# A change to a kernel

A Trainium2 kernel in Tile. Each change is traced through the code before it is run; then its result is given, and at the end why.

## The inputs

From the reference program:

~~~python
D_MODEL = 1024
BATCH = 1
SEQ = 128
DEPTH = 2
DEC_BATCH = 1
DEC_SEQ = 512
PAST_LEN = 128
GRID_W = 64
N_MIXERS = 2
N_CONV_LAYERS = (DEPTH + 1) // 2
N_SSD_LAYERS = DEPTH // 2
CONV_WIDTH = 2 * D_MODEL
CONV_K = 31
SSD_INNER = 2 * D_MODEL
SSD_HEAD_DIM = 64
SSD_HEADS = SSD_INNER // SSD_HEAD_DIM
SSD_GROUPS = 4
D_STATE = 128
SSD_CONV_K = 5
CHUNK = 128
XBC_DIM = SSD_INNER + 2 * SSD_GROUPS * D_STATE
SSD_PROJ_DIM = SSD_INNER + XBC_DIM + 2 * SSD_HEADS
EPS = 1e-6
kernel_name = 'conv_ssd_hybrid_diffusion_step'
_drawn_inputs = setup_inputs
def setup_inputs(seed: int = 0) -> dict:
    key = jax.random.key(seed)
    ks = jax.random.split(key, 32)
    f32 = jnp.float32
    nc, ns = N_CONV_LAYERS, N_SSD_LAYERS
    def nrm(k, shape, s):
        return jax.random.normal(k, shape, f32) * s
    def dt_bias(k):
        dt = jnp.exp(jax.random.uniform(k, (ns, SSD_HEADS), f32, math.log(1e-3), math.log(1e-1)))
        return dt + jnp.log(-jnp.expm1(-dt))
    state_shape = (DEC_BATCH, ns, SSD_HEADS, SSD_HEAD_DIM, D_STATE)
    return {
        'x_prompt': nrm(ks[0], (BATCH, SEQ, D_MODEL), 1.0),
        'x_sample': nrm(ks[1], (DEC_BATCH, DEC_SEQ, D_MODEL), 1.0),
        'state_fwd': nrm(ks[2], state_shape, 0.5),
        'state_bwd': nrm(ks[3], state_shape, 0.5),
        'c': nrm(ks[4], (DEC_BATCH, D_MODEL), 1.0),
        'c_ctx': nrm(ks[5], (D_MODEL,), 1.0),
        'ada_w': nrm(ks[6], (DEPTH, D_MODEL, 3 * D_MODEL), 0.5 * D_MODEL ** -0.5),
        'ada_b': nrm(ks[7], (DEPTH, 3 * D_MODEL), 0.02),
        'norm_g': 1.0 + nrm(ks[8], (DEPTH, D_MODEL), 0.1),
        'conv_w_in': nrm(ks[9], (nc, D_MODEL, 3 * CONV_WIDTH), D_MODEL ** -0.5),
        'conv_b_in': nrm(ks[10], (nc, 3 * CONV_WIDTH), 0.02),
        'conv_w_dw': nrm(ks[11], (nc, CONV_K, CONV_WIDTH), CONV_K ** -0.5),
        'conv_b_dw': nrm(ks[12], (nc, CONV_WIDTH), 0.02),
        'conv_ln_g': 1.0 + nrm(ks[13], (nc, CONV_WIDTH), 0.1),
        'conv_ln_b': nrm(ks[14], (nc, CONV_WIDTH), 0.02),
        'conv_w_out': nrm(ks[15], (nc, CONV_WIDTH, D_MODEL), CONV_WIDTH ** -0.5),
        'ssd_w_in': nrm(ks[16], (ns, D_MODEL, SSD_PROJ_DIM), D_MODEL ** -0.5),
        'ssd_w_conv': nrm(ks[17], (ns, SSD_CONV_K, XBC_DIM), SSD_CONV_K ** -0.5),
        'ssd_b_conv': nrm(ks[18], (ns, XBC_DIM), 0.02),
        'ssd_dt_bias_f': dt_bias(ks[19]),
        'ssd_dt_bias_b': dt_bias(ks[20]),
        'ssd_a_log_f': jnp.log(jax.random.uniform(ks[21], (ns, SSD_HEADS), f32, 1.0, 16.0)),
        'ssd_a_log_b': jnp.log(jax.random.uniform(ks[22], (ns, SSD_HEADS), f32, 1.0, 16.0)),
        'ssd_d': 1.0 + nrm(ks[23], (ns, SSD_HEADS), 0.1),
        'ssd_norm_g': 1.0 + nrm(ks[24], (ns, SSD_INNER), 0.1),
        'ssd_w_out': nrm(ks[25], (ns, SSD_INNER, D_MODEL), SSD_INNER ** -0.5),
        'final_norm_g': 1.0 + nrm(ks[26], (D_MODEL,), 0.1),
    }
def setup_inputs(seed=0):
    import zlib
    import numpy as np
    out = dict(_drawn_inputs(seed))
    spreads = {}
    factors = {'conv_b_in': 8.0, 'conv_b_dw': 6.715, 'conv_ln_b': 8.0, 'ssd_d': 5.682}
    for name, (base, spread) in spreads.items():
        noise = np.random.default_rng([zlib.crc32(name.encode()), seed]).standard_normal(out[name].shape)
        drawn = base * np.exp(spread * noise) if base else spread * noise
        out[name] = jnp.asarray(drawn.astype(out[name].dtype))
    for name, factor in factors.items():
        out[name] = (out[name] * factor).astype(out[name].dtype)
    return out
~~~

## The kernel

This version passes the check below. Parts that the changes do not touch are left out, as marked.

~~~python
from contextlib import ExitStack
import concourse.bass as bass
import concourse.tile as tile
from concourse import mybir
from concourse._compat import with_exitstack
F32 = mybir.dt.float32
F32R = mybir.dt.float32r
I32 = mybir.dt.int32
AF = mybir.ActivationFunctionType
ALU = mybir.AluOpType
P = 128
NT = 640
NP = 128
HN = 320
KD = 8
EPS = 1e-6
CK = 31
NH = 32
NG = 4
PW = 642
_C = {}
# ... lines 22 to 34 left out
def trunk(ctx: ExitStack, tc: tile.TileContext, a: dict):
    nc = tc.nc
    PSUM = bass.MemoryType.PSUM
    gp = ctx.enter_context(tc.tile_pool(name="gp", bufs=1))
    dr = ctx.enter_context(tc.tile_pool(name="dr", bufs=1, space=bass.MemoryType.DRAM))
    V, S, G, T = nc.vector, nc.scalar, nc.gpsimd, nc.tensor
# ... lines 41 to 43 left out
    def c(name, i=0, n=1):
        o = _C[name][0] + i
        if o >= NCST:
            return cst0[0][:, o - NCST : o - NCST + n]
        return cst[:, o : o + n]
    eye = c("eye", 0, 128)
    ones = gp.tile([P, P], F32, name="ones")
    V.memset(ones, 1.0)
    junk = gp.tile([P, 1], F32, name="junk1")
    epsb = gp.tile([P, 1], F32, name="epsb")
# ... lines 54 to 56 left out
        x.append(gp.tile([P, NT], F32, name=f"x{k}"))
    def split_w(src, n, sub, pool=gp, bufs=(2, 3, 3)):
        wf = pool.tile([P, 1024], F32, tag="wf", bufs=bufs[0], name="wf")
        nc.sync.dma_start(out=wf[:, :n], in_=src)
        wh = pool.tile([P, 1024], F32R, tag="wh", bufs=bufs[1], name="wh")
        S.copy(out=wh[:, :n], in_=wf[:, :n])
        wl = pool.tile([P, 1024], F32R, tag="wl", bufs=bufs[2], name="wl")
        sub.tensor_sub(out=wl[:, :n], in0=wf[:, :n], in1=wh[:, :n].bitcast(F32))
        return wh, wl
# ... lines 66 to 69 left out
    S.activation(out=scz[:, :, 0:2], in_=c("cond", 0, 16).rearrange("p (k c) -> p k c", c=2), func=AF.Silu)
    S.activation(out=junk, in_=scz[:, 0, 0:1], func=AF.Sqrt, scale=0.0, bias=epsb)
# ... lines 72 to 77 left out
        ws = []
# ... lines 79 to 83 left out
    def ada_products(ws, ps, busy=None):
# ... lines 85 to 91 left out
        S.copy(out=row, in_=ps[:, 0:256])
# ... lines 93 to 96 left out
    def ada_bias(l, b, ps, act=False):
# ... lines 98 to 102 left out
    def ada_block(l, b, ws, ps, busy=None):
# ... lines 104 to 107 left out
        S.activation(out=gsc[l][:, k, :], in_=mod[l][:, k, 1], func=AF.Identity, scale=c(f"ng{l}", k), bias=c(f"ng{l}", k))
    EVEN = ((0, HN, 0), (HN, NT, 0))
    ODD = ((0, 384, 0), (384, NT, 128))
    def dense(ps, wh, wl, wcol, hi, lo, first, last, banks=EVEN):
        ws, wls = wh[:, wcol : wcol + 128], wl[:, wcol : wcol + 128]
# ... lines 113 to 115 left out
    def dense_all(ps, wh, wl, tiles, wofs, banks=EVEN):
        nk = len(tiles)
        for b, (t0, t1, at) in enumerate(banks):
            for k, (hi, lo) in enumerate(tiles):
                ws, wls = wh[:, wofs[k] : wofs[k] + 128], wl[:, wofs[k] : wofs[k] + 128]
                for n, (w, t) in enumerate(((ws, hi), (ws, lo), (wls, hi))):
                    T.matmul(ps[:, b, at : at + t1 - t0], lhsT=w, rhs=t[:, t0:t1], start=k == 0 and n == 0, stop=k == nk - 1 and n == 2)
    SEGS = ((0, slice(0, 64)), (1, slice(64, HN)))
    def halves(t):
        return t.rearrange("p (b n) -> p b n", b=2)
    def gated_residual(l, m, ps):
        for cd, sl in SEGS:
            xv = halves(x[m])[:, :, sl]
            V.scalar_tensor_tensor(out=xv, in0=ps[:, :, sl], scalar=gain(l, m, cd), in1=xv, op0=ALU.mult, op1=ALU.add)
    FIVE = tuple((ch * 128, 128) for ch in range(5))
    def column_sums(ps, tiles, parts=FIVE):
        for i, (t0, nt) in enumerate(parts):
# ... lines 133 to 135 left out
    def spread(ps, col, parts=FIVE):
        for i, (t0, nt) in enumerate(parts):
            last = T.matmul(ps[:, t0 : t0 + nt], lhsT=col[0:nt, i : i + 1].broadcast_to([nt, P]), rhs=eye[0:nt, 0:nt], start=True, stop=True)
        return ps[:, 0 : parts[-1][0] + parts[-1][1]], last
    QN = 160
# ... lines 141 to 145 left out
        S.activation(out=r, in_=ps, func=AF.Sqrt, scale=1.0 / n, bias=epsb)
        V.reciprocal(out=r, in_=r)
# ... lines 148 to 152 left out
    def hbuf(name, dt=F32R):
        return gp.tile([P, NT], dt, tag="hT", bufs=16, name=name)
    def modulate(l, k, t, o, sub=V, act=False):
        hi, lo = hbuf("h_hi"), hbuf("h_lo")
        for cd, sl in SEGS:
# ... lines 158 to 165 left out
        sub.tensor_sub(out=lo, in0=o, in1=hi.bitcast(F32))
        return hi, lo
    def keep_order(begun):
        prev = {}
        for ins in nc.cur_bb.bb.instructions[begun:]:
            e = str(ins.engine)
            if e in prev:
                tc.add_manual_dep(ins, prev[e], mybir.DependencyInfo(mybir.DependencyClass.NoSync, mybir.DependencyReason.DATA), reason="order")
# ... lines 174 to 178 left out
    def mm(name):
        return pp.tile([P, 2, 512], F32, tag="mm", bufs=2, name=name)
    tm_ctx = ctx.enter_context(ExitStack())
    tmp = tm_ctx.enter_context(tc.tile_pool(name="tm", bufs=1))
    cst0.append(tmp.tile([P, NCST0], F32, name="cst0"))
    px_ctx = ExitStack()
    px = px_ctx.enter_context(tc.tile_pool(name="xps", bufs=1, space=PSUM))
    with tc.tile_pool(name="sp", bufs=1) as sp, tc.tile_pool(name="sps", bufs=1, space=PSUM) as sps:
        def stt(name):
            return sp.tile([P, NT], F32, tag="st", bufs=11, name=name)
# ... lines 189 to 201 left out
        with tc.high_priority(offset=1000):
            for k in range(KD):
                sq = stt("rms_sq")
# ... lines 205 to 209 left out
        S.activation(out=junk, in_=rs0[:, 0:1], func=AF.Sigmoid)
# ... lines 211 to 223 left out
    with tc.tile_pool(name="l0", bufs=1) as lp:
        def cs(name, dt=F32):
            return lp.tile([P, NT], dt, tag="cs", bufs=32, name=name)
# ... lines 227 to 230 left out
        order = [1]
# ... lines 232 to 238 left out
        def in_tile(mt):
            while len(ahead) < 2 and order:
                m = order.pop(0)
                ahead.append((m, split_w(a["w_in1"][m], 1024, G)))
            m, (wh, wl) = ahead.pop(0)
            assert m == mt
            ps = mm(f"u{mt}_")
            dense_all(ps, wh, wl, h, [k * 128 for k in range(KD)])
            return ps
# ... lines 248 to 263 left out
        def rows(t):
            return t.rearrange("p (r w) -> p r w", w=64)
        def conv(items, npool, final=False):
            order = sorted((t for t in range(CK) if t != 15), key=lambda t: -abs(t - 15))
# ... lines 268 to 273 left out
            for tap in taps:
                d = tap - 15
                lo, hi = max(0, -d), min(64, 64 - d)
                for (i, v), acc in zip(items, accs):
                    V.scalar_tensor_tensor(out=rows(acc)[:, :, lo:hi], in0=rows(v)[:, :, lo + d : hi + d], scalar=w_dw(i, tap), in1=rows(acc)[:, :, lo:hi], op0=ALU.mult, op1=ALU.add)
            for (i, v), acc in zip(items, accs):
# ... lines 280 to 285 left out
                ea = e[:, :, :]
# ... lines 287 to 296 left out
                for tap in late:
                    d = tap - 15
                    lo, hi = max(0, -d), min(64, 64 - d)
# ... lines 300 to 310 left out
        def ln_sums(i, ps):
            sq = tmp.tile([P, NT], F32, tag="tm", bufs=2, name="sq")
# ... lines 313 to 320 left out
        def side(i):
            ps = mm("side")
            row = None
            if loaded:
                l, b, ws = loaded.pop(0)
# ... lines 326 to 337 left out
        def gated(i):
# ... lines 339 to 342 left out
            bias = turned(sd, psa)
            item = gate(i, sg, psa)
            bias()
            return item
        def z_tile(j):
            ps = in_tile(32 + j)
            sz[j] = cs(f"sz{j}")
            S.activation(out=halves(sz[j]), in_=ps[:, :, 0:HN], func=AF.Silu, bias=c("b_in", 32 + j))
# ... lines 351 to 383 left out
        for i in range(LAG, 16):
            sq = tmp.tile([P, NT], F32, tag="tm", bufs=2, name="sq")
# ... lines 386 to 393 left out
        def then(ins):
            if todo:
                tc.add_manual_dep(ins.ins, todo[-1].ins.name, mybir.DependencyInfo(mybir.DependencyClass.NoSync, mybir.DependencyReason.DATA), reason="order")
            todo.append(ins)
        with tc.high_priority(offset=1000):
            V.tensor_add(out=ssum, in0=ssum, in1=pst[:, :, 0:QN])
            mq, rq = mr[:, 0], mr[:, 1]
# ... lines 401 to 415 left out
        yh, yl, scaled = [], [], []
# ... lines 417 to 422 left out
        def gate_z(i):
            then(V.tensor_mul(out=sz[i], in0=scaled[i], in1=sz[i]))
            hi = cs("y_hi", F32R) if i < 9 else hbuf("y_hi")
            S.copy(out=hi, in_=sz[i])
            lo = cs("y_lo", F32R)
# ... lines 428 to 439 left out
        S.activation(out=junk, in_=yh[15][:, 0:1].bitcast(F32), func=AF.Sqrt, scale=0.0, bias=epsb)
# ... lines 441 to 444 left out
        sqs = []
        for pi, (m0, nm) in enumerate(((0, 2), (2, 4), (6, 2))):
# ... lines 447 to 449 left out
            for kp in range(8):
                wh, wl = w_next()
# ... lines 452 to 454 left out
            for j in range(nm):
                m = m0 + j
                gated_residual(0, m, pss[j])
                sq = cs("rms_sq")
                S.activation(out=sq, in_=x[m], func=AF.Square)
                if m == 0:
                    acc = sq
                elif m < 6:
                    V.tensor_add(out=acc, in0=acc, in1=sq)
                else:
                    sqs.append(sq)
        wfirst = [split_w(w, 1024, V) for w in (a["w_dt"], a["w_xbc"][0], a["w_xbc"][1])]
        pgs = []
        def gates(n):
            for _ in range(n):
                if not pgs or len(pgs[-1][1]) == 2:
                    pgs.append((mo("ada"), []))
                l, b, ws = loaded.pop(0)
                pgs[-1][1].append((l, b, ada_products(ws, pgs[-1][0][:, len(pgs[-1][1]), :])))
        rps = mm("rps")
        gates(2)
        quarter_sums(rps[:, 0, HN : HN + QN], acc, True, False)
        for n, sq in enumerate(sqs):
            quarter_sums(rps[:, 0, HN : HN + QN], sq, False, n == 1)
        gates(2)
        rs1 = quarter_spread(rps, quarter_rstd(rps[:, 0, HN : HN + QN], 1024, lambda name: lp.tile([P, QN], F32, name=name)))
        for ps, blocks in pgs:
            for n, (l, b, row) in enumerate(blocks):
                ada_turn(row, ps[:, n, 256:260])
                ada_bias(l, b, ps[:, n, 256:260])
        first = [mm("dt"), mm("xs"), mo("xs")]
        h = []
        xr = []
        for k in range(KD):
            xr.append(cs("xr"))
            V.tensor_mul(out=halves(xr[k]), in0=halves(x[k]), in1=rs1)
            h.append(modulate(1, k, xr[k], cs("modo"), V, k % 2 == 1))
            for ps, (wh, wl) in zip(first, wfirst):
                dense(ps, wh, wl, k * 128, *h[k], k == 0, k == 7, ODD)
    tm_ctx.close()
    ap_ctx.close()
    l1_ctx = ctx.enter_context(ExitStack())
    lp = l1_ctx.enter_context(tc.tile_pool(name="l1", bufs=1))
    if True:
        def t2k(name):
# ... lines 500 to 510 stand in the diff
            G.memset(t[:, 0:2], 0.0)
            G.memset(t[:, 130:132], 0.0)
            G.memset(t[:, 644:646], 0.0)
            up.append(t)
        nup = [0]
        def evacuate(ps):
            u = up[nup[0] % 2]
            nup[0] += 1
            S.copy(out=u[:, 2:130], in_=ps[:, 0, 0:NP])
            S.copy(out=halves(u[:, 132:644]), in_=ps[:, :, 128:384])
            return u
        msk = lp.tile([P, P], I32, name="msk")
        nc.sync.dma_start(out=msk, in_=a["msk"])
        colt = [lp.tile([P, 5, P], F32, name=f"cols{n}") for n in (1, 2)]
        cols1, cols2 = ([t[:, ch, :] for ch in range(5)] for t in colt)
        decb = lp.tile([P, P, 3], F32, name="decb")
        acd = dr.tile([P, 384], F32, name="acd")
        decd = dr.tile([P, 3], F32, name="decd")
        def at(back, ch, h):
            return 64 * back + 32 * (ch // 3) + h, ch % 3 * 128
        def tr(name):
            return lp.tile([P, NT], F32, tag="yhl", bufs=8, name=name)[:, 0:384]
        def chunks(t):
            return t.rearrange("p (c l) -> p c l", l=128)
        xr, rp, e, q, t, u, v, one = (tr(n) for n in ("xr", "rp", "e", "q", "t", "u", "v", "one"))
        G.memset(xr, 0.0)
        G.memset(one, 1.0)
        G.memset(chunks(one)[0:64, :, 0:1], 0.0)
        G.memset(chunks(one)[64:128, :, 127:128], 0.0)
        with tc.high_priority(offset=1000):
            an = lp.tile([P, 1], F32, name="an")
            S.activation(out=an, in_=c("alog"), func=AF.Exp)
            pdt = first[0]
            for r in (0, 64):
                S.activation(out=xr[r : r + 32, :], in_=pdt[r : r + 32, 0, 0:384], func=AF.Identity, bias=c("dtb")[r : r + 32, :])
                V.tensor_scalar(out=xr[r + 32 : r + 64, 0:256], in0=pdt[r + 32 : r + 64, 1, 128:384], scalar1=c("dtb")[r + 32 : r + 64, :], scalar2=None, op0=ALU.add)
        ready = {j: evacuate(first[1 + j]) for j in range(2)}
        pa_ctx.close()
        pq = ctx.enter_context(tc.tile_pool(name="l1ps", bufs=1, space=PSUM))
        def time_steps():
            V.scalar_tensor_tensor(out=e, in0=xr, scalar=-1.0, in1=xr, op0=ALU.mult, op1=ALU.min)
            S.activation(out=e, in_=e, func=AF.Exp)
            V.tensor_scalar(out=rp, in0=xr, scalar1=0.0, scalar2=None, op0=ALU.max)
            S.activation(out=v, in_=rp, func=AF.Exp, scale=-1.0)
            V.tensor_scalar(out=q, in0=e, scalar1=2.0, scalar2=None, op0=ALU.add)
            V.reciprocal(out=q, in_=q)
            V.tensor_mul(out=t, in0=e, in1=q)
            V.tensor_mul(out=t, in0=t, in1=t)
            V.tensor_scalar(out=u, in0=t, scalar1=1.0 / 17, scalar2=None, op0=ALU.mult)
            for n in (15, 13, 11, 9, 7, 5, 3):
                V.scalar_tensor_tensor(out=u, in0=u, scalar=1.0 / n, in1=t, op0=ALU.add, op1=ALU.mult)
            V.tensor_scalar(out=u, in0=u, scalar1=1.0, scalar2=2.0, op0=ALU.add, op1=ALU.mult)
            V.tensor_mul(out=q, in0=q, in1=u)
            V.tensor_mul(out=v, in0=v, in1=q)
            V.tensor_add(out=v, in0=v, in1=rp)
            S.activation(out=v, in_=v, func=AF.Ln)
            V.tensor_mul(out=e, in0=e, in1=q)
            V.tensor_add(out=e, in0=e, in1=rp)
            V.tensor_scalar(out=q, in0=e, scalar1=an, scalar2=-1.0, op0=ALU.mult, op1=ALU.mult)
            ac = rp
            V.tensor_tensor_scan(out=ac[0:64, :], data0=one[0:64, :], data1=q[0:64, :], initial=0.0, op0=ALU.mult, op1=ALU.add)
            V.tensor_tensor_scan(out=ac[64:128, ::-1], data0=one[64:128, ::-1], data1=q[64:128, ::-1], initial=0.0, op0=ALU.mult, op1=ALU.add)
            nc.sync.dma_start(out=acd, in_=ac)
            V.tensor_sub(out=chunks(t)[0:64], in0=chunks(ac)[0:64, :, 127:128].broadcast_to([64, 3, 128]), in1=chunks(ac)[0:64])
            V.tensor_sub(out=chunks(t)[64:128], in0=chunks(ac)[64:128, :, 0:1].broadcast_to([64, 3, 128]), in1=chunks(ac)[64:128])
            V.scalar_tensor_tensor(out=v, in0=xr, scalar=0.0, in1=v, op0=ALU.min, op1=ALU.add)
            V.tensor_sub(out=v, in0=ac, in1=v)
            ea = u
            S.activation(out=ea, in_=ac, func=AF.Exp)
            S.activation(out=t, in_=t, func=AF.Exp)
            V.tensor_mul(out=t, in0=t, in1=e)
            de = lp.tile([P, 3], F32, name="de")
            V.tensor_copy(out=de[0:64, :], in_=chunks(ea)[0:64, :, 127])
# ... lines 584 to 657 stand in the diff
                ch = 4 - step if back else 1 + step
                nx = ch - 1 if back else ch + 1
                ps = chunk_state(ch, back)
                st[nx] = lp.tile([P, 512], F32, tag="st", bufs=6, name="stn")
                r, col = at(back, ch, o8)
# ... lines 663 to 814 stand in the diff
            if mp < 3:
                wh, wl = split_w(a["w_out2"][3, mp], 1024, V)
                for k in range(4):
                    w[k, mp] = wh[:, k * 256 : k * 256 + 256], wl[:, k * 256 : k * 256 + 256]
                continue
            wf = gp.tile([P, 1024], F32, tag="wf", bufs=2, name="wf")
            nc.sync.dma_start(out=wf, in_=a["w_out2"][3, mp])
            for kp in range(2):
                wh, wl = hbuf("wh3")[:, 0:512], hbuf("wl3")[:, 0:512]
                S.copy(out=wh, in_=wf[:, kp * 512 : kp * 512 + 512])
                V.tensor_sub(out=wl, in0=wf[:, kp * 512 : kp * 512 + 512], in1=wh.bitcast(F32))
                for k in range(2):
                    w[2 * kp + k, mp] = wh[:, k * 256 : k * 256 + 256], wl[:, k * 256 : k * 256 + 256]
        parts = ((0, 128), (128, 128), (256, 64))
        for b in (1, 0):
            tok = slice(b * HN, b * HN + HN)
            acc = lp.tile([P, HN], F32, tag="xs", bufs=3, name="acc")
            for m in range(KD):
                ps = mm("o2")[:, 0, 0:HN]
                for k in range(4):
                    wh, wl = (z[:, m % 2 * 128 : m % 2 * 128 + 128] for z in w[k, m // 2])
                    for n, (wt, t) in enumerate(((wh, yh[k]), (wh, yl[k]), (wl, yh[k]))):
                        T.matmul(ps, lhsT=wt, rhs=t[:, tok], start=k == 0 and n == 0, stop=k == 3 and n == 2)
                for cd, sl in SEGS:
                    xv = x[m][:, tok][:, sl]
                    V.scalar_tensor_tensor(out=xv, in0=ps[:, sl], scalar=gain(1, m, cd), in1=xv, op0=ALU.mult, op1=ALU.add)
                if m == 0:
                    S.activation(out=acc, in_=x[m][:, tok], func=AF.Square)
                else:
                    sq = lp.tile([P, HN], F32, tag="xs", bufs=3, name="sq")
                    S.activation(out=sq, in_=x[m][:, tok], func=AF.Square)
                    if m < KD - 1:
                        V.tensor_add(out=acc, in0=acc, in1=sq)
            ps = pq.tile([P, 512], F32, tag="b", bufs=3, name="rps")
            column_sums(ps[:, 384:387], [acc, sq], parts)
# ... lines 850 to 853 left out
            rs, _ = spread(ps, rc, parts)
            for k in range(KD):
                o = lp.tile([P, 512], F32, tag="st", bufs=6, name="fo")[:, 0:HN]
                V.scalar_tensor_tensor(out=o, in0=x[k][:, tok], scalar=c("fg", k), in1=rs, op0=ALU.mult, op1=ALU.mult)
                nc.sync.dma_start(out=a["o_y"][:, k, tok], in_=o)
def layout(inp):
# ... lines 860 to 883 left out
    def put(name, arr):
        lo, hi = _C[name]
        cs[: arr.shape[0], lo:hi] = arr
    def cols(v):
# ... lines 888 to 913 left out
def unlayout(o_y, o_st):
    import numpy as np
    y = np.ascontiguousarray(o_y.transpose(2, 1, 0)).reshape(2, HN, 1024)
    st = np.ascontiguousarray(o_st.reshape(2, NG, P, 8, 64).transpose(0, 1, 3, 4, 2)).reshape(2, 1, 1, NH, 64, 128)
# ... lines 918 to 937 left out
~~~

## The check

Each version is built for the chip and then run in the instruction-level simulator with its race detector on. The run must end, and the outputs must be finite and agree with the reference within bounds. A version can fail by a data race, a semaphore race, a deadlock, NaN or inf, wrong values, a read of memory that it has not written, or a refusal by the build. The simulator fills memory that was never written with NaN and refuses most reads of bytes that still belong to an earlier tile. Tile gives a tile its slot at its first write; tiles of one tag take their slots in the order in which the code first writes them, while other ready work may be reordered; a deadlock over slots is found when the kernel is built. The race detector takes semaphore waits and drains, with what follows from them, as order. Queue order serves between TensorE's matmuls and transposes, except in the row-tile case below; on another engine it does not order a compute instruction's write after an earlier compute instruction's read, whatever the distance. It also counts as data races, when nothing orders them, two engines on one PSUM bank and 32-partition quadrant, reads included; two matmuls from different row tiles of one tiling mode into one bank and quadrant; and two Pool instructions in which different Q7 cores both read or both write the same 16 partitions, the cores being counted from each operand's start partition. A wait on an engine's compute instruction covers its earlier compute instructions. Most reads of SBUF or PSUM bytes last written under another tensor's name are refused, padding included.

## Change 1, to the kernel above

~~~diff
--- before.py
+++ after.py
@@ -500,11 +500,6 @@
             return lp.tile([P, 656], F32, tag="xs", bufs=3, name=name)
         def tnt(name):
             return t2k(name)[:, 0:NT]
-        def in_tile(name, src):
-            ps = mm(name)
-            wh, wl = split_w(src, 1024, V)
-            dense_all(ps, wh, wl, h, [k * 128 for k in range(KD)], ODD)
-            return ps
         up = []
         for i in range(2):
             t = lp.tile([P, 646], F32, name=f"up{i}")
@@ -584,74 +579,186 @@
             V.tensor_copy(out=de[64:128, :], in_=chunks(ea)[64:128, :, 0])
             nc.sync.dma_start(out=decd, in_=de)
             nc.sync.dma_start(out=decb, in_=decd.unsqueeze(0).broadcast_to([P, P, 3]))
-            for n, z in enumerate((v, ea, t, e)):
-                pt = pq.tile([P, 512], F32, tag="b", bufs=3, name="pt")
-                for ch in range(3):
-                    T.transpose(pt[:, ch * 128 : ch * 128 + 128], z[:, ch * 128 : ch * 128 + 128], eye)
-                pv = pt[:, 0:384].rearrange("p (c d b h) -> p c d b h", c=3, d=2, b=2)
-                cv_ = colt[n // 2][:, :, 64 * (n % 2) : 64 * (n % 2) + 64].rearrange("p c (d h) -> p c d h", d=2)
-                S.copy(out=cv_[:, 0:3], in_=pv[:, :, :, 0, :])
-                V.tensor_copy(out=cv_[:, 3:5], in_=pv[:, 0:2, :, 1, :])
+            return v, ea, t, e
+        def turn_columns(n, z):
+            pt = pq.tile([P, 512], F32, tag="b", bufs=3, name="pt")
+            for ch in range(3):
+                T.transpose(pt[:, ch * 128 : ch * 128 + 128], z[:, ch * 128 : ch * 128 + 128], eye)
+            pv = pt[:, 0:384].rearrange("p (c d b h) -> p c d b h", c=3, d=2, b=2)
+            cv_ = colt[n // 2][:, :, 64 * (n % 2) : 64 * (n % 2) + 64].rearrange("p c (d h) -> p c d h", d=2)
+            S.copy(out=cv_[:, 0:3], in_=pv[:, :, :, 0, :])
+            V.tensor_copy(out=cv_[:, 3:5], in_=pv[:, 0:2, :, 1, :])
+        clock = [0.0]
+        done = set()
+        pending = []
+        def later(wait, what, key=None):
+            pending.append((clock[0] + wait, what, key))
+        def emit_pending(i):
+            due, what, key = pending.pop(i)
+            with tc.high_priority(offset=AHEAD):
+                what()
+            if key:
+                done.add(key)
+        class Stream:
+            def __init__(self, gen):
+                self.gen, self.alive = gen, True
+                self.step()
+            def step(self):
+                try:
+                    with tc.high_priority(offset=AHEAD):
+                        wait, self.needs = next(self.gen)
+                    self.due = clock[0] + wait
+                except StopIteration:
+                    self.alive = False
+            def free(self):
+                return all(n in done for n in self.needs)
+        def drive(filler, streams):
+            needs = next(filler, None)
+            while True:
+                streams[:] = [z for z in streams if z.alive]
+                hit = [z for z in streams if z.free() and z.due <= clock[0]]
+                if hit:
+                    hit[0].step()
+                    continue
+                hit = [i for i, p in enumerate(pending) if p[0] <= clock[0]]
+                if hit:
+                    emit_pending(hit[0])
+                    continue
+                if needs is not None and all(n in done for n in needs):
+                    needs = next(filler, None)
+                    continue
+                due = [z.due for z in streams if z.free()] + [p[0] for p in pending]
+                if not due:
+                    assert needs is None and not streams, (needs, [z.needs for z in streams])
+                    return
+                clock[0] = max(clock[0], min(due))
+        wsrc, wready = [], []
+        def w_fill(n):
+            while len(wready) < n and wsrc:
+                ap_, sub = wsrc.pop(0)
+                wready.append(split_w(ap_, 1024, sub))
+        def weights():
+            w_fill(1)
+            w = wready.pop(0)
+            w_fill(1)
+            return w
+        def dense_steps(ps, wh, wl, tiles, wofs, banks):
+            nk = len(tiles)
+            for b, (t0, t1, at_) in enumerate(banks):
+                for k, (hi, lo) in enumerate(tiles):
+                    ws, wls = wh[:, wofs[k] : wofs[k] + 128], wl[:, wofs[k] : wofs[k] + 128]
+                    for n, (w, t_) in enumerate(((ws, hi), (ws, lo), (wls, hi))):
+                        T.matmul(ps[:, b, at_ : at_ + t1 - t0], lhsT=w, rhs=t_[:, t0:t1], start=k == 0 and n == 0, stop=k == nk - 1 and n == 2)
+                        clock[0] += (t1 - t0) / 2400 + 0.0135
+                    if k % 2:
+                        yield ()
         def xbc(name, j, tag, bufs):
-            u = ready.pop(j) if j in ready else evacuate(in_tile(name, a["w_xbc"][j]))
+            if j in ready:
+                u = ready.pop(j)
+            else:
+                ps = mm(name)
+                wh, wl = weights()
+                yield from dense_steps(ps, wh, wl, h, [k * 128 for k in range(KD)], ODD)
+                u = evacuate(ps)
             acc = lp.tile([P, PW], F32, tag=tag, bufs=bufs, name=name)
             S.activation(out=acc, in_=u[:, 0:PW], func=AF.Identity, scale=c("w_c", j * 5), bias=c("b_c", j))
             for d in range(1, 5):
                 V.scalar_tensor_tensor(out=acc, in0=u[:, d : d + PW], scalar=c("w_c", j * 5 + d), in1=acc, op0=ALU.mult, op1=ALU.add)
-            silu[name] = S.activation(out=acc, in_=acc, func=AF.Silu)
+            S.activation(out=acc, in_=acc, func=AF.Silu)
             return acc
-        silu = {}
         def cofs(ch):
             return 0 if ch == 0 else 2 + ch * 128
         D8 = lambda ap: ap.rearrange("p (h q) -> p h q", h=8)
         def bc64(cols, o):
             return cols[:, o : o + 8].unsqueeze(2).broadcast_to([P, 8, 64])
-        grp = {}
-        def to_tokens(src, dst):
-            for c0, c1 in ((1, 5), (0, 1)):
+        grp = [{} for _ in range(NG)]
+        TURN = 11.0
+        def to_tokens(src, dst, key):
+            def part(c0, c1):
                 pt = pq.tile([P, 512], F32, tag="tr", bufs=1, name="ptx")
                 for ch in range(c0, c1):
                     T.transpose(pt[:, (ch - c0) * 128 : (ch - c0) * 128 + 128], src[:, cofs(ch) : cofs(ch) + 128], eye)
+                    clock[0] += 0.109
                 S.copy(out=dst[:, c0:c1, :], in_=pt[:, 0 : (c1 - c0) * 128].rearrange("p (c n) -> p c n", n=128))
-        def phase_x(g):
-            xt = lp.tile([P, 5, 512], F32, tag="xt", bufs=2, name="xt")
-            grp[g] = dict(xt=[xt[:, ch, :] for ch in range(5)])
-            for j in range(4):
-                xs = xbc("xs", 4 * g + j, "xs", 3)
-                to_tokens(xs, xt[:, :, j * 128 : j * 128 + 128])
-                yield
-        def phase_bc(g):
-            B = xbc("B", 16 + g, "bc", 2)
-            Bt = lp.tile([P, 5, 128], F32, tag="Bt", bufs=1, name="Bt")
-            to_tokens(B, Bt)
-            yield
-            C = xbc("C", 20 + g, "bc", 2)
-            grp[g].update(B=B, Bt=Bt, C=C, silu=silu["C"])
-            yield
-        last_spread, last_root = {}, {}
-        def phase_z(g):
-            zt = grp[g]["zt"] = lp.tile([P, 4, NT], F32, tag="zs", bufs=1, name="zs")
-            for j in range(4):
-                with ExitStack() as hold:
-                    if g and j == 2:
-                        hold.enter_context(tc.issue_after(last_spread[g - 1].ins))
-                    ps = in_tile("pz", a["w_z"][4 * g + j])
-                zh = halves(zt[:, j])
-                S.activation(out=zh[:, :, 64:HN], in_=ps[:, :, 128:384], func=AF.Silu)
-                S.activation(out=zh[:, :, 0:64], in_=ps[:, 0, 0:NP].rearrange("p (b n) -> p b n", b=2), func=AF.Silu)
-                yield
-        def phase_b(g):
-            xt, B, Bt, C = (grp[g][n] for n in ("xt", "B", "Bt", "C"))
+            later(TURN, lambda: part(1, 5))
+            later(TURN + 2.0, lambda: part(0, 1), key)
+        def x_tile(g, j):
+            if j == 0:
+                if g > 1:
+                    yield (("gated", g - 2),)
+                xt = lp.tile([P, 5, 512], F32, tag="xt", bufs=2, name="xt")
+                grp[g].update(xt=xt)
+            xt = grp[g]["xt"]
+            xs = yield from xbc("xs", 4 * g + j, "xs", 3)
+            to_tokens(xs, xt[:, :, j * 128 : j * 128 + 128], ("x", g, j))
+        def b_tile(g):
+            if g:
+                yield (("scan", g - 1),)
+            B = grp[g]["B"] = yield from xbc("B", 16 + g, "bc", 2)
+            Bt = grp[g]["Bt"] = lp.tile([P, 5, 128], F32, tag="Bt", bufs=1, name="Bt")
+            to_tokens(B, Bt, ("B", g))
+        def c_tile(g):
+            if g:
+                yield (("scan", g - 1),)
+            grp[g]["C"] = yield from xbc("C", 20 + g, "bc", 2)
+            done.add(("C", g))
+        def z_tile(g, j):
+            if j == 0:
+                if g:
+                    yield (("normed", g - 1),)
+                grp[g]["zt"] = lp.tile([P, 4, NT], F32, tag="zs", bufs=1, name="zs")
+            ps = mm("pz")
+            wh, wl = weights()
+            yield from dense_steps(ps, wh, wl, h, [k * 128 for k in range(KD)], ODD)
+            zh = halves(grp[g]["zt"][:, j])
+            S.activation(out=zh[:, :, 64:HN], in_=ps[:, :, 128:384], func=AF.Silu)
+            S.activation(out=zh[:, :, 0:64], in_=ps[:, 0, 0:NP].rearrange("p (b n) -> p b n", b=2), func=AF.Silu)
+            done.add(("z", g, j))
+        def out2(g, mp):
+            yield (("norm", g),)
+            yh, yl = grp[g]["yh"], grp[g]["yl"]
+            wh, wl = weights()
+            for j in range(2):
+                ps = mm("o2")
+                yield from dense_steps(ps, wh, wl, list(zip(yh, yl)), [k * 256 + j * 128 for k in range(4)], EVEN)
+                gated_residual(1, 2 * mp + j, ps)
+            done.add(("out2", g, mp))
+        def decays(g, ch):
             o8 = 8 * g
+            gfs = []
+            for hq in range(2):
+                gf = lp.tile([P, 512], F32, tag="gf", bufs=4, name="gf").rearrange("p (h n) -> p h n", h=4)
+                gb = lp.tile([P, 512], F32, tag="gb", bufs=2, name="gb").rearrange("p (h n) -> p h n", h=4)
+                for back, gt in enumerate((gf, gb)):
+                    o = 32 * back + o8 + 4 * hq
+                    r, col = at(back, ch, o8 + 4 * hq)
+                    nc.scalar.dma_start(out=gt, in_=acd[r : r + 4, col : col + 128].unsqueeze(0).broadcast_to([P, 4, 128]))
+                    G.tensor_sub(out=gt, in0=gt, in1=cols1[ch][:, o : o + 4].unsqueeze(2).broadcast_to([P, 4, 128]))
+                V.copy_predicated(out=gf, mask=msk.unsqueeze(1).broadcast_to([P, 4, 128]), data=gb)
+                gfs.append(gf)
+            for gf in gfs:
+                S.activation(out=gf, in_=gf, func=AF.Exp)
+            return gfs
+        ORDER = (4, 3, 2, 1, 0)
+        ORDER3 = (4, 3, 0, 2, 1)
+        def scan(g, T_):
+            yield 0.0, [("B", g), ("x", g, 3)] + [("cols",)] * (g == 0)
+            B, Bt = grp[g]["B"], grp[g]["Bt"]
+            xt = [grp[g]["xt"][:, ch, :] for ch in range(5)]
+            o8 = 8 * g
+            order = ORDER if g < 3 else ORDER3
             sf, sb = {}, {}
             for st, key, c0 in ((sf, "st_f", 1), (sb, "st_b", 4)):
                 st[c0] = lp.tile([P, 512], F32, tag="st", bufs=6, name=f"{key}{c0}")
-                nc.sync.dma_start(out=st[c0], in_=a[key][g])
+                nc.scalar.dma_start(out=st[c0], in_=a[key][g])
+            if g == 0:
+                grp[g]["gfs"] = decays(g, order[0])
             def chunk_state(ch, back):
                 xw = lp.tile([P, 512], F32, tag="xw", bufs=2, name="xw")
                 G.tensor_mul(out=D8(xw), in0=D8(xt[ch]), in1=bc64(cols2[ch], 32 * back + o8))
                 ps = pq.tile([P, 512], F32, tag="b", bufs=3, name="pst")
                 T.matmul(ps, lhsT=Bt[:, ch, :], rhs=xw, start=True, stop=True)
+                clock[0] += 0.86
                 return ps
             def chain(step, back):
                 st = sb if back else sf
@@ -663,152 +770,178 @@
                 dec = decb[:, r : r + 8, col // 128].unsqueeze(2).broadcast_to([P, 8, 64])
                 G.tensor_mul(out=D8(st[nx]), in0=D8(st[ch]), in1=dec)
                 V.tensor_add(out=st[nx], in0=st[nx], in1=ps)
-            def spare(name):
-                return pq.tile([P, 512], F32, tag="b", bufs=3, name=name) if g < 3 else pq.tile([P, 512], F32, tag="tr", bufs=1, name=name)
             def final_prompt(back):
                 ps = chunk_state(0, back)
                 o = lp.tile([P, 512], F32, tag="st", bufs=6, name="stp")
                 S.copy(out=o, in_=ps)
                 nc.sync.dma_start(out=a["o_st"][back, g], in_=o)
-            def decays(ch):
-                gfs = []
-                for hq in range(2):
-                    gf = lp.tile([P, 512], F32, tag="gf", bufs=5, name="gf").rearrange("p (h n) -> p h n", h=4)
-                    gb = lp.tile([P, 512], F32, tag="gf", bufs=5, name="gb").rearrange("p (h n) -> p h n", h=4)
-                    for back, gt in enumerate((gf, gb)):
-                        o = 32 * back + o8 + 4 * hq
-                        r, col = at(back, ch, o8 + 4 * hq)
-                        nc.sync.dma_start(out=gt, in_=acd[r : r + 4, col : col + 128].unsqueeze(0).broadcast_to([P, 4, 128]))
-                        G.tensor_sub(out=gt, in0=gt, in1=cols1[ch][:, o : o + 4].unsqueeze(2).broadcast_to([P, 4, 128]))
-                    V.copy_predicated(out=gf, mask=msk.unsqueeze(1).broadcast_to([P, 4, 128]), data=gb)
-                    with ExitStack() as hold:
-                        if True:
-                            hold.enter_context(tc.issue_after(grp[g]["silu"].ins))
-                            if g:
-                                hold.enter_context(tc.issue_after(last_root[g - 1].ins))
-                        S.activation(out=gf, in_=gf, func=AF.Exp)
-                    gfs.append(gf)
-                return gfs
-            def chunk_y(ch, gfs):
+            for s_ in range(3):
+                yield 3.0 * (s_ > 0), ()
+                chain(s_, 0)
+            yield 3.0, [("C", g)]
+            C = grp[g]["C"]
+            y = None
+            def turn_y(ch, y):
+                pt = pq.tile([P, 512], F32, tag="b", bufs=3, name="pty")
+                for j in range(4):
+                    T.transpose(pt[:, j * 128 : j * 128 + 128], y[:, j * 128 : j * 128 + 128], eye)
+                    clock[0] += 0.109
+                V.tensor_add(out=xt[ch], in0=xt[ch], in1=pt)
+                done.add(("y", g, ch))
+            for n, ch in enumerate(order):
                 l0 = cofs(ch)
+                gfs = grp[g]["gfs"]
+                if n < 3:
+                    chain(n, 1)
+                if n < 4:
+                    grp[g]["gfs"] = decays(g, order[n + 1])
+                elif g < 3:
+                    grp[g + 1]["gfs"] = decays(g + 1, (ORDER if g < 2 else ORDER3)[0])
+                if n:
+                    yield 0.1 * T_, ()
+                    turn_y(order[n - 1], y)
+                yield 0.1 * T_, ()
                 pcb = pq.tile([P, 512], F32, tag="b", bufs=3, name="pcb")
                 T.matmul(pcb[:, 0:128], lhsT=B[:, l0 : l0 + 128], rhs=C[:, l0 : l0 + 128], start=True, stop=True)
+                clock[0] += 0.22
                 cbd = lp.tile([P, 1], F32, tag="cbd", bufs=2, name="cbd")
                 V.scalar_tensor_tensor(out=pcb[:, 128:256], in0=pcb[:, 0:128], scalar=1.0, in1=eye, op0=ALU.mult, op1=ALU.mult, accum_out=cbd)
                 co = lp.tile([P, 8], F32, tag="co", bufs=2, name="co")
                 V.scalar_tensor_tensor(out=co, in0=cols2[ch][:, 96 + o8 : 104 + o8], scalar=cbd, in1=c("d", o8, 8), op0=ALU.mult, op1=ALU.add)
-                y = lp.tile([P, 512], F32, tag="y", bufs=2, name="y")
+                y = lp.tile([P, 512], F32, tag="y", bufs=1, name="y")
                 G.tensor_mul(out=D8(y), in0=D8(xt[ch]), in1=co.unsqueeze(2).broadcast_to([P, 8, 64]))
                 for gf in gfs:
                     V.tensor_mul(out=gf, in0=gf, in1=pcb[:, 0:128].unsqueeze(1).broadcast_to([P, 4, 128]))
                 if ch:
-                    for st, o in ((sf, 64 + o8), (sb, 96 + o8)):
+                    for m, (st, o) in enumerate(((sf, 64 + o8), (sb, 96 + o8))):
+                        if m:
+                            yield 0.15 * T_, ()
                         po = pq.tile([P, 512], F32, tag="b", bufs=3, name="po")
                         T.matmul(po, lhsT=C[:, l0 : l0 + 128], rhs=st[ch], start=True, stop=True)
+                        clock[0] += 0.86
                         yo = lp.tile([P, 512], F32, tag="yo", bufs=2, name="yo")
                         V.tensor_mul(out=D8(yo), in0=D8(po), in1=bc64(cols1[ch], o))
                         G.tensor_add(out=y, in0=y, in1=yo)
+                if n < 2:
+                    yield 0.1 * T_, ()
+                    final_prompt(n)
+                yield 0.15 * T_, ()
                 py = pq.tile([P, 512], F32, tag="b", bufs=3, name="py")
                 for hh in range(8):
                     r, col = hh % 2 * 64, hh // 2 * 128
                     T.matmul(py[r : r + 64, col : col + 128], lhsT=xt[ch][:, hh * 64 : hh * 64 + 64], rhs=gfs[hh // 4][:, hh % 4, :], start=True, stop=True)
-                yt = lp.tile([P, 512], F32, tag="yo", bufs=2, name="yt")
-                S.copy(out=yt, in_=py)
-                pt = spare("pty")
+                clock[0] += 1.1
+                S.copy(out=xt[ch], in_=py)
+                yield (0.35 if n < 4 else 0.0) * T_, ()
+            done.add(("scan", g))
+            yield 5.0, ()
+            turn_y(order[4], y)
+        def norm(g, sides):
+            chs = {(0, 1): (0, 1, 2, 3, 4), (1,): (0, 3, 4), (0,): (0, 1, 2)}[sides]
+            yield 0.0, [("y", g, ch) for ch in chs] + ([("out2", g - 1, mp) for mp in range(4)] if g else [])
+            xt = grp[g]["xt"]
+            if "yh" not in grp[g]:
+                grp[g].update(yh=[], yl=[])
+            yh, yl = grp[g]["yh"], grp[g]["yl"]
+            zt = None
+            for j in range(4):
+                yield 0.0, [("z", g, j)]
+                zt = grp[g]["zt"]
+                for b in sides:
+                    for z, yv in (
+                        (zt[:, j, b * HN : b * HN + 64], xt[:, 0, j * 128 + 64 * b : j * 128 + 64 * b + 64]),
+                        (zt[:, j, b * HN + 64 : b * HN + HN].rearrange("p (c n) -> p c n", c=2), xt[:, 1 + 2 * b : 3 + 2 * b, j * 128 : j * 128 + 128]),
+                    ):
+                        V.tensor_mul(out=z, in0=z, in1=yv)
+            done.add(("gated", g))
+            rows, tok = slice(64 * sides[0], 64 * sides[-1] + 64), slice(HN * sides[0], HN * sides[-1] + HN)
+            ps = {}
+            for j in range(4):
+                sqs = []
+                for b in sides:
+                    sqs.append(lp.tile([P, 512], F32, tag=("xw", "yo")[b], bufs=2, name="ysq"))
+                    S.activation(out=sqs[-1][:, 0:HN], in_=zt[:, j, b * HN : b * HN + HN], func=AF.Square)
+                yield 2.0, ()
+                if j == 0:
+                    ps[sides[0]] = pq.tile([P, 512], F32, tag="tr", bufs=1, name="rms")
+                    sums = ps[sides[0]][:, HN : HN + QN]
+                for b, sq in zip(sides, sqs):
+                    for q_ in (0, 1):
+                        r = 64 * b + 32 * q_
+                        T.matmul(sums[r : r + 32, :], lhsT=ones[:, 0:32], rhs=sq[:, q_ * QN : q_ * QN + QN], start=j == 0, stop=j == 3)
+                clock[0] += 0.3
+            rq = lp.tile([P, QN], F32, tag="rq", bufs=1, name="rq")[rows]
+            S.activation(out=rq, in_=sums[rows], func=AF.Sqrt, scale=1.0 / 512, bias=epsb[rows])
+            V.reciprocal(out=rq, in_=rq)
+            for b in sides:
+                yield 4.0, ()
+                if b not in ps:
+                    ps[b] = pq.tile([P, 512], F32, tag="tr", bufs=1, name="rms")
+                for q_ in (2 * b, 2 * b + 1):
+                    T.matmul(ps[b][:, q_ % 2 * QN : q_ % 2 * QN + QN], lhsT=eye[rows, 32 * q_ : 32 * q_ + 1].broadcast_to([rows.stop - rows.start, P]), rhs=rq, start=True, stop=True)
+                clock[0] += 0.6
+                sl = slice(b * HN, b * HN + HN)
                 for j in range(4):
-                    T.transpose(pt[:, j * 128 : j * 128 + 128], y[:, j * 128 : j * 128 + 128], eye)
-                V.tensor_add(out=yt, in0=yt, in1=pt)
-                zt = grp[g]["zt"]
-                if ch:
-                    t0 = (0, 64, 192, 384, 512)[ch]
-                    zv, yv = zt[:, :, t0 : t0 + 128], yt.rearrange("p (j n) -> p j n", j=4)
-                else:
-                    zv, yv = zt.rearrange("p j (b n) -> p j b n", b=2)[:, :, :, 0:64], yt.rearrange("p (j b n) -> p j b n", j=4, b=2)
-                V.tensor_mul(out=zv, in0=zv, in1=yv)
-            for s in range(3):
-                chain(s, 0)
-                yield
-            for back in range(2):
-                final_prompt(back)
-            yield
-            zt = grp[g]["zt"]
-            yh, yl = [], []
-            grp[g].update(yh=yh, yl=yl)
+                    if len(yh) < 4:
+                        for lst in (yh, yl):
+                            lst.append(lp.tile([P, NT], F32R, tag="yhl", bufs=8, name="yhl") if g < 3 else hbuf("yhl"))
+                    t_ = zt[:, j]
+                    V.scalar_tensor_tensor(out=t_[:, sl], in0=t_[:, sl], scalar=c("sn_g", 4 * g + j), in1=ps[b][:, 0:HN], op0=ALU.mult, op1=ALU.mult)
+                    S.copy(out=yh[j][:, sl], in_=t_[:, sl])
+                    V.tensor_sub(out=yl[j][:, sl], in0=t_[:, sl], in1=yh[j][:, sl].bitcast(F32))
+            done.add(("normed", g))
+            yield 3.0, ()
+            done.add(("norm", g))
+        AHEAD = 300
+        fill = []
+        def item(gen, src=None, sub=V):
+            if src is not None:
+                wsrc.append((src, sub))
+            fill.append(gen)
+        for j in range(4):
+            item(x_tile(0, j), a["w_xbc"][j] if j > 1 else None, G)
+        item(b_tile(0), a["w_xbc"][16], G)
+        item(c_tile(0), a["w_xbc"][20], G)
+        for j in range(4):
+            item(x_tile(1, j), a["w_xbc"][4 + j], G)
+        for g in range(NG):
+            if 0 < g < 3:
+                for j in range(4):
+                    item(x_tile(g + 1, j), a["w_xbc"][4 * (g + 1) + j])
+            if 0 < g < 3:
+                for mp in range(4):
+                    item(out2(g - 1, mp), a["w_out2"][g - 1, mp], G)
             for j in range(4):
-                for lst in (yh, yl):
-                    lst.append(lp.tile([P, NT], F32R, tag="yhl", bufs=8, name="yhl") if g < 3 else hbuf("yhl"))
-            def normalised(sides):
-                ps = {b: spare("rms") for b in sides}
-                sums = ps[sides[0]][:, HN : HN + QN]
-                rows, tok = slice(64 * sides[0], 64 * sides[-1] + 64), slice(HN * sides[0], HN * sides[-1] + HN)
-                for j in range(4):
-                    sqs = []
-                    for b in sides:
-                        sqs.append(lp.tile([P, 512], F32, tag=("xw", "yo")[b], bufs=2, name="ysq"))
-                        S.activation(out=sqs[-1][:, 0:HN], in_=zt[:, j, b * HN : b * HN + HN], func=AF.Square)
-                    for b, sq in zip(sides, sqs):
-                        for q in (0, 1):
-                            r = 64 * b + 32 * q
-                            T.matmul(sums[r : r + 32, :], lhsT=ones[:, 0:32], rhs=sq[:, q * QN : q * QN + QN], start=j == 0, stop=j == 3)
-                r = lp.tile([P, QN], F32, tag="rq", bufs=1, name="rq")[rows]
-                last_root[g] = S.activation(out=r, in_=sums[rows], func=AF.Sqrt, scale=1.0 / 512, bias=epsb[rows])
-                V.reciprocal(out=r, in_=r)
-                for b in sides:
-                    for q in (2 * b, 2 * b + 1):
-                        last_spread[g] = T.matmul(ps[b][:, q % 2 * QN : q % 2 * QN + QN], lhsT=eye[rows, 32 * q : 32 * q + 1].broadcast_to([rows.stop - rows.start, P]), rhs=r, start=True, stop=True)
-                for j in range(4):
-                    t = zt[:, j]
-                    for b in sides:
-                        sl = slice(b * HN, b * HN + HN)
-                        V.scalar_tensor_tensor(out=t[:, sl], in0=t[:, sl], scalar=c("sn_g", 4 * g + j), in1=ps[b][:, 0:HN], op0=ALU.mult, op1=ALU.mult)
-                    S.copy(out=yh[j][:, tok], in_=t[:, tok])
-                    V.tensor_sub(out=yl[j][:, tok], in0=t[:, tok], in1=yh[j][:, tok].bitcast(F32))
-                    yield
-            order = (4, 3, 2, 1, 0) if g < 3 else (4, 3, 0, 2, 1)
-            gfs = decays(order[0])
-            for n, ch in enumerate(order):
-                if n < 3:
-                    chain(n, 1)
-                ready = gfs
-                if PRE and n < 4:
-                    gfs = decays(order[n + 1])
-                chunk_y(ch, ready)
-                if not PRE and n < 4:
-                    gfs = decays(order[n + 1])
-                yield
-                if g == 3 and n == 2:
-                    yield from normalised((1,))
-            yield from normalised((0, 1) if g < 3 else (0,))
-        def out2(g):
-            yh, yl = grp[g]["yh"], grp[g]["yl"]
-            for mp in range(4):
-                wh, wl = split_w(a["w_out2"][g, mp], 1024, G)
-                for j in range(2):
-                    ps = mm("o2")
-                    dense_all(ps, wh, wl, list(zip(yh, yl)), [k * 256 + j * 128 for k in range(4)])
-                    gated_residual(1, 2 * mp + j, ps)
-                yield
-        AHEAD = 1000
-        PRE = True
-        def rest(*gens):
-            for g in gens:
-                for _ in g:
-                    pass
-        x0 = phase_x(0)
+                item(z_tile(g, j), a["w_z"][4 * g + j])
+            if g < 3:
+                item(b_tile(g + 1), a["w_xbc"][17 + g])
+                item(c_tile(g + 1), a["w_xbc"][21 + g])
+            else:
+                for mp in range(4):
+                    item(out2(g - 1, mp), a["w_out2"][g - 1, mp], G)
+        def filler():
+            for f in fill:
+                yield from f
+                yield ()
+        begun = len(nc.cur_bb.bb.instructions)
         with tc.high_priority(offset=AHEAD):
-            next(x0)
-            next(x0)
-        time_steps()
-        rest(x0)
-        for g in range(NG):
-            rest(phase_bc(g))
-            rest(phase_z(g))
-            if g:
-                rest(out2(g - 1))
-            with tc.high_priority(offset=AHEAD):
-                rest(phase_b(g))
-            if g < 3:
-                rest(phase_x(g + 1))
+            for n, z in enumerate(time_steps()):
+                later(42.0 + n, lambda n=n, z=z: turn_columns(n, z), ("cols",) if n == 3 else None)
+        def scans():
+            for g, T_ in enumerate((13.0, 21.0, 21.0, 16.0)):
+                yield from scan(g, T_)
+        def norms():
+            for g in range(3):
+                yield from norm(g, (0, 1))
+            yield from norm(3, (1,))
+            yield from norm(3, (0,))
+        drive(filler(), [Stream(scans()), Stream(norms())])
+        prev = None
+        for ins in nc.cur_bb.bb.instructions[begun:]:
+            if ins.engine == mybir.EngineType.PE:
+                if prev is not None:
+                    tc.add_manual_dep(ins, prev, mybir.DependencyInfo(mybir.DependencyClass.NoSync, mybir.DependencyReason.DATA), reason="order")
+                prev = ins.name
         yh, yl = grp[3]["yh"], grp[3]["yl"]
         w = {}
         for mp in range(4):
~~~

### Trace

1. The diff in order.
   - The old `in_tile` in layer 1 goes.
   - `time_steps` now returns `v, ea, t, e`. The column transposes become `turn_columns` (PSUM tag "b", 3 slots).
   - A build-time clock is added: `later`, `Stream`, `drive`, `w_fill`, `dense_steps`.
   - `xbc` becomes a generator. `to_tokens` defers two parts through `later(TURN, ...)` and `later(TURN + 2.0, ...)`, each with a PSUM tile of tag "tr", bufs=1.
   - `x_tile`, `b_tile`, `c_tile`, `z_tile` and `out2` become filler items gated by `done` keys.
   - `decays` uses "gf" bufs=4 and "gb" bufs=2. "y" drops to bufs=1.
   - `scan` keeps its result in `xt[ch]`. `turn_y` adds the turned `y` there.
   - `norm` uses tag "tr" for its `rms` tiles and yields between its matmuls.
   - The item list, `drive(...)` and a chain over all PE instructions follow.

2. Space. "gf" held 5 tiles of 2048 bytes; "gf" plus "gb" hold 6, which adds 2048 bytes. "y" gives 2048 back. The other tags keep their counts, so SBUF does not grow. PSUM tags stay mm, b and tr.

3. Does overwriting `xt[ch]` with `S.copy(out=xt[ch], in_=py)` destroy input still needed? The forward chain reads chunks 1, 2, 3 before the chunk loop. `chain(n, 1)` reads chunk 4, 3, 2 at n = 0, 1, 2, each ahead of that chunk's copy. `final_prompt(n)` reads `xt[0]` at n = 0 and 1, while chunk 0 is copied at n = 4, or n = 2 in `ORDER3`. The input is intact each time. `turn_y` has a single PSUM input, which VectorE accepts.

4. Is one "y" slot enough? For n ≥ 1 `turn_y(order[n-1], y)` is emitted before the new `y` is written, and the last one before the next `scan`. The slot frees in order. For "gf", chunk n holds 2 and `decays` for n+1 takes 2; the pair after that waits for `py` of chunk n, which stands earlier. "st" holds at most 6: sf1, sb4, sf2, sf3, sf4, sb3; the seventh comes after chunk 4's `po` reads.

5. Do weights match their items? `wsrc` is filled in `item` order and popped in filler order. `x_tile(0,0)` and `x_tile(0,1)` have no source and take `ready`. B uses 16, then 17+g; C uses 20, then 21+g; `out2(g-1)` uses `[g-1, mp]`. They match, and 2 of 3 "wh" slots are in use at once.

6. Can the `done` keys block each other? `b_tile(1)` needs scan 0, which needs B0, C0, x03 and cols, all emitted earlier. `x_tile(2,0)` needs gated 0, which needs z(0,j) and y(0,ch). `out2(0)` needs norm 0. Norm 1 needs out2(0) and z1, which stand before b2. There is no cycle at this level.

7. The "xs" slots: a dense tile costs 4·6·(0.16+0.0135) + 4·6·(0.1067+0.0135) = 7.05 on the clock. The fourth "xs" tile is written at about 15.2, after the parts of the first tile (due 11 and 13). Those reads precede it.

8. The "tr" slot: can a deferred `part` be emitted while a `rms` tile is open? The lines are `ps[sides[0]] = pq.tile([P, 512], F32, tag="tr", bufs=1, name="rms")` at j == 0, then `yield 2.0, ()` before each of j = 1, 2, 3, then `yield 4.0, ()` before the spread matmuls into the same `ps[0]`. For g < 3 the tile is open for at least 10 clock units.

9. What is pending in norm 0? Before scan 0 ends the filler has 12 dense tiles, 84.6 units, plus at most about 27 of transposes and scan matmuls, so it reaches `b_tile(1)` by about 112. Scan 0 starts at 45 (cols, due 42+3), waits 9 + 3.85·13 = 59, and spends about 22 in its own matmuls, so it ends at 126 or later. The filler is therefore stopped at `yield (("scan", g - 1),)` when `done.add(("scan", g))` runs. Call that time 0.

10. The run from 0, filler steps costing 1.041 (first bank) or 0.721 (second).
   - B1 goes 1.041, 2.082, 3.123, 4.164, 4.885, 5.606.
   - The scan stream, due at 5.0, runs `turn_y`: 6.042, and ("y",0,0) is done.
   - Norm 0 passes all z keys, emits squares for j = 0, due 8.042.
   - B1 ends at 7.484. `to_tokens` books parts due 18.484 and 20.484.
   - C1 begins, 8.525: norm j = 0 matmuls open `rms`, 8.825, next due 10.825.
   - 10.907: j = 1, 11.207, due 13.207.
   - 13.69: j = 2, 13.99, due 15.99.
   - C1 ends at 15.432. `x_tile(2,0)` begins, its gated key being done; 16.473: j = 3, 16.773. The spread is due at 20.773.
   - Filler 17.514, 18.555: the B1 part is due and `emit_pending` emits four transposes into a new "tr" tile `ptx`.
   - The spread into `ps[0]` comes only after 20.773.
   The margin is over 2 units, so small errors in the count do not change the order.

11. Could the scheduler run the spread before `ptx` anyway? The closing loop links every PE instruction from `begun` to its predecessor with `tc.add_manual_dep(ins, prev, ...)`. So the spread matmuls into `rms` stand behind the transposes into `ptx`. `ptx` gets its slot at its first write, and the only "tr" slot belongs to `rms` until the spread and the VectorE reads of `ps[b][:, 0:HN]` are done. The transposes wait for the slot, the slot waits for the spread, the spread waits for the transposes. High priority does not alter a dependency or the slot count.

12. Do later groups escape? Norm 1 and norm 2 have the same form: `b_tile(g+1)` is released by the scan's end and `norm(g)` starts about 5 later. They need no separate count, as norm 0 already closes the loop.

13. Weighing. Data flow, weights, space and the `done` keys hold in the lines printed. The PE chain together with one "tr" slot and a `rms` tile kept open across yields forms a cycle on every schedule, since the emission order is fixed while building. The forecast is a slot deadlock found by the build, ahead of any value or race.

Verdict before the run: it deadlocks (chance of passing: 12 in 100).

### Result

The version deadlocked.

~~~text
DeadlockException: Deadlock detected!
Tile gf_7885 (needed by I-7887, InstDMACopy from kernel.py::735) is waiting for a slot of tag 'gf' (without tag= or offset=, a tile's tag is its name) of pool 'l1' (bufs=4); all of that tag's slots are held by gf_7194, gf_7201, gf_7643, gf_7650.
Tile gb_8147 (needed by I-8150, InstDMACopy from kernel.py::735) is waiting for a slot of tag 'gb' (without tag= or offset=, a tile's tag is its name) of pool 'l1' (bufs=2); all of that tag's slots are held by gb_7886, gb_7893.
Tile xw_7583 (needed by I-7584, InstTensorTensor from kernel.py::758) is waiting for a slot of tag 'xw' (without tag= or offset=, a tile's tag is its name) of pool 'l1' (bufs=2); all of that tag's slots are held by xw_7496, xw_7543.
Tile wh_7626 (needed by I-7627, InstTensorCopy from kernel.py::62) is waiting for a slot of tag 'wh' (without tag= or offset=, a tile's tag is its name) of pool 'gp' (bufs=3); all of that tag's slots are held by wh_7330, wh_7420, wh_7533.
Tile wf_7829 (needed by I-7830, InstDMACopy from kernel.py::60) is waiting for a slot of tag 'wf' (without tag= or offset=, a tile's tag is its name) of pool 'gp' (bufs=2); all of that tag's slots are held by wf_7624, wf_7740.
Tile ptx_7449 (needed by I-7450, InstMatmult from kernel.py::680) is waiting for a slot of tag 'tr' of pool 'l1ps' (bufs=1); all of that tag's slots are held by rms_7340.
If the tiles on a line above must be live at the same time, raise bufs= for their tag or give some of them another tag.
  line 1067, in kernel: with tile.TileContext(nc, schedule_with_timeline_sim=True) as tc:
~~~

## Trying a fix

Steps 8 to 11 found it: `ptx_7449` waits for the only "tr" slot, `rms_7340` holds it, and the PE chain puts its spread behind the transposes. The gf, gb, xw, wh and wf lines fit queues behind that. The tile kept open over yields needs a tag with spare slots: "b".

~~~diff
--- before.py
+++ after.py
@@ -864,5 +864,5 @@
                 yield 2.0, ()
                 if j == 0:
-                    ps[sides[0]] = pq.tile([P, 512], F32, tag="tr", bufs=1, name="rms")
+                    ps[sides[0]] = pq.tile([P, 512], F32, tag="b", bufs=3, name="rms")
                     sums = ps[sides[0]][:, HN : HN + QN]
                 for b, sq in zip(sides, sqs):
~~~

Every other "b" tile is written and read without a yield between, so at most two of three slots are live in emission order. The second `rms` and each `ptx` also close within one step, so one "tr" slot serves. PSUM keeps its banks. Counts for gf, st, xw, yo, wh and yhl stay within their slots. The main risk is a hidden race or value fault in code the deadlock kept from running. Chance of passing: 80 in 100.

The patched version passed the check.

The run confirms that one line cures the fault for the check, with races and values passing as well; the patched version was not run on a chip. It keeps the streams, the deferred parts and the PE chain. While a first `rms` tile is open, the other "b" tiles share two slots instead of three. The second `rms` tile stays in "tr": its spread and VectorE reads stand in one step, so it needs no mending.

## Why change 1 failed

The deciding rule comes from Tile's slot at first write plus this code's closing loop, which turns emission order into dependencies: a tile kept open across a yield needs a slot beyond those that other tiles of its tag take meanwhile. That the pair belongs to norm 0 and a part of B1 is likely, from the recounted clock.

Before the change, `spare` used tag "b" for g < 3, the transposes of `to_tokens` were not deferred, and no printed loop chained the PE instructions of layer 1.

On a chip. The build stops while the instructions are being ordered, so no program exists and nothing reaches a chip.

The trace in hindsight. Steps 8, 10 and 11 decided it.

Step 10 is false in "Filler 17.514, 18.555": from 16.773 two steps of 1.041 give 17.814 and 18.855. The part, due 18.484, is still emitted before the spread at 20.773, now 1.918 ahead; "over 2 units" holds only against the due time (2.289).

Step 12 rested on an uncounted guess that norms 1 and 2 have "the same form"; no run tested it. The other counts recompute correctly: 7.05 per tile, 84.6, 59, and 126. The patched version's pass, which leaves the slots of y, gf and st and the `done` keys as they were, settles that these do not deadlock.

To carry over. When PE work is interleaved by generators and then chained in emission order, check for each tag with few slots whether a tile stays open across a yield while another stream, the filler or a deferred part can first write a tile of that tag.
